# A change to a kernel

A Trainium2 kernel in raw Bass. Each change is traced through the code before it is run; then its result is given, and at the end why.

## The inputs

From the reference program:

~~~python
D_MODEL = 1024
BATCH = 1
SEQ = 512
DEPTH = 2
N_MIXERS = 2
N_A_LAYERS = (DEPTH + 1) // 2
N_B_LAYERS = DEPTH // 2
EPS = 1e-6
HG_HEADS = 6
HG_KDIM = 128
HG_VDIM = 128
HG_CHUNK = 64
HG_F = HG_HEADS * HG_KDIM
HG_V = HG_HEADS * HG_VDIM
MLA_HEADS = 6
MLA_Q_LORA = 384
MLA_KV_LORA = 256
MLA_NOPE = 128
MLA_ROPE = 64
MLA_QK = MLA_NOPE + MLA_ROPE
MLA_VDIM = 128
ROPE_THETA = 10000.0
Q_BLOCK = 128
MEM_LEN = 256
MEM_HEADS = 4
MEM_HDIM = 64
MEM_W = MEM_HEADS * MEM_HDIM
MIX_W = 768
OUT_W = MIX_W + MEM_W
HG_IN_W = 2 * HG_F + 2 * HG_V + MEM_W
MLA_IN_W = MLA_Q_LORA + MLA_KV_LORA + MLA_ROPE + MEM_W
D_FF = 2816
CONV_W = 3
DEPTH_2 = 1
CTX_LEN = 256
GRID_W = 64
W_CONV = 512
W_FNO = 512
N_FGROUPS = 4
N_HEADS = 8
HEAD_DIM = 64
W_ATTN = N_HEADS * HEAD_DIM
WIN_H = 8
WIN_W = 16
Q_BLOCK_W = 16
K_BLOCK_W = 2 * WIN_W
N_BRANCH = 3
NEG_INF = -1e30
D_IN = 4 * W_CONV + 2 * W_FNO + 4 * W_ATTN + N_BRANCH * D_MODEL
KV_LO = 4 * W_CONV + 2 * W_FNO + W_ATTN
def setup_inputs(seed=0):
    out = dict(first_inputs(seed))
    for name, value in second_inputs(seed + 1).items():
        if name != "x":
            out[name + "_2"] = value
    return out
def setup_inputs(seed=0):
    import zlib
    import numpy as np
    out = dict(_drawn_inputs(seed))
    spreads = {}
    factors = {'mix_norm_g': 3.416,
     'ffn_norm_g': 2.847,
     'mem_norm_g': 8.0,
     'mem_q_norm_g': 8.0,
     'mem_k_norm_g': 8.0,
     'conv_b': 2.941,
     'hg_lb_logits': 2.729,
     'hg_out_norm_g': 4.768,
     'mla_qa_norm_g': 8.0,
     'mla_kva_norm_g': 8.0,
     'mla_q_norm_g': 8.0,
     'mla_k_norm_g': 8.0,
     'ctx_2': 8.0,
     'c_ctx_2': 3.944,
     'norm_g_2': 5.454,
     'b_ada_2': 8.0,
     'b_in_2': 8.0,
     'b_conv_2': 64.0,
     'rpb_2': 200.0,
     'w_br_c_2': 2.769}
    for name, (base, spread) in spreads.items():
        noise = np.random.default_rng([zlib.crc32(name.encode()), seed]).standard_normal(out[name].shape)
        drawn = base * np.exp(spread * noise) if base else spread * noise
        out[name] = __import__('jax').numpy.asarray(drawn.astype(out[name].dtype))
    for name, factor in factors.items():
        out[name] = (out[name] * factor).astype(out[name].dtype)
    return out
~~~

## The kernel

This version passes the check below. Parts that the changes do not touch are left out, as marked.

~~~python
from contextlib import ExitStack
import numpy as np
import concourse.bass as bass
from concourse import mybir
from concourse.alu_op_type import AluOpType as ALU
F32, F32R, U32, I32 = mybir.dt.float32, mybir.dt.float32r, mybir.dt.uint32, mybir.dt.int32
ACT = mybir.ActivationFunctionType
AX = mybir.AxisListType.X
P, T, D, KC = 128, 512, 1024, 8
NMEM = 256
FF = 2816
FC = FF // P
HH = 6
# ... lines 14 to 21 left out
S_O0 = S_Z0B + 7
S_U0 = S_O0 + 4
S_D0 = S_U0 + 22
S_Z1 = S_D0 + 16
S_UQ = S_Z1 + 4
S_UKV = S_UQ + 3
S_O1 = S_UKV + 3
S_U1 = S_O1 + 4
S_D1 = S_U1 + 22
# ... lines 31 to 47 left out
for _name, _c in VEC:
    VOFF[_name] = _n
# ... lines 50 to 56 stand in the diff
    _n += _c
NC = _n
NC0 = COFF["b64"]
TWO_PI = 2 * np.pi
# ... lines 61 to 64 left out
class Chain:
    def __init__(self, eng, sem):
        self.eng, self.sem, self.n = eng, sem, 0
    def __call__(self, ins):
        self.n += 1
        ins.then_inc(self.sem, 1)
        self.eng.wait_ge(self.sem, self.n)
def build(nc, dr, out):
    KB = 1024
    base = 16512
    RAW, WHI, WLO, HR, XT, CONST, SCR, WORK = (base + KB * k for k in (0, 16, 32, 48, 80, 96, 106, 118))
    def at(name, off, shape, dt=F32):
        return nc.alloc_sbuf_tensor_at(name, shape, dt, offset=off)
# ... lines 78 to 80 left out
    hh = at("hh", HR, [P, KC, T], F32R)
    hl = at("hl", HR + 16 * KB, [P, KC, T], F32R)
    xT = at("xT", XT, [P, KC, T])
    con = at("con", CONST, [P, NC])
# ... lines 85 to 91 stand in the diff
    sqacc, rstd = scr[:, 0, :], scr[:, 1, :]
    tb = [scr[:, 2, :], scr[:, 3, :]]
    def w(name, kb, shape, dt=F32):
        return at(name, WORK + int(kb * KB), shape, dt)
# ... lines 96 to 104 left out
    hq, hk, hb, hgate = (w(n, k, [P, HH, T]) for n, k in (("hq", 0), ("hk", 12), ("hb", 24), ("hgate", 36)))
    hv = w("hv", 48, [P, 4, HH * P])
    hA = w("hA", 60, [P, HH, T])
    qm0 = w("qm0", 72, [P, 2, T])
    km0 = w("km0", 84, [P, 2, NMEM])
# ... lines 110 to 115 stand in the diff
    z1 = w("z1", 0, [P, 8, T])
    mqn, mqr, mkn, mkr = (w("mqn", 16, [P, HH, T]), w("mqr", 28, [P, 3, T]), w("mkn", 34, [P, HH, T]),
                          w("mkr", 46, [P, 3, T]))
    mv = w("mv", 52, [P, 4, HH * P])
    cosT, sinT = w("cosT", 64, [P, T]), w("sinT", 66, [P, T])
# ... lines 121 to 126 stand in the diff
    wq, wk, wcz, wvr = (w(n, k, [P, 4, T]) for n, k in (("wq", 0), ("wk", 8), ("wcz", 16), ("wvr", 24)))
    vtok = w("vtok", 32, [P, 8, T])
# ... lines 129 to 154 left out
    ps = nc.alloc_psum_tensor("ps", [P, 8, T], F32)
    def cc(name, a=0, n=None):
        return con[:, COFF[name] + a:COFF[name] + a + (n or dict(CON)[name])]
    def vv(name, j=0, n=1):
        return vec[:, VOFF[name] + j:VOFF[name] + j + n]
# ... lines 160 to 166 left out
    with ExitStack() as ctx:
        def sem(name):
            return ctx.enter_context(nc.semaphore(name))
        raw_ready = [sem("raw_ready0"), sem("raw_ready1")]
        hi_ready, lo_ready = sem("hi_ready"), sem("lo_ready")
        used = sem("used")
        emptied = sem("emptied")
        x_in, v_in, c_in, k_in, m_in = (sem(n) for n in ("x_in", "v_in", "c_in", "k_in", "m_in"))
# ... lines 175 to 180 stand in the diff
        f_acc, f_tap, f_conv, f_silu, f_g, f_hi, f_lo = (sem(n) for n in ("f_acc", "f_tap", "f_conv", "f_silu", "f_g", "f_hi", "f_lo"))
        g_act, g_dve = sem("g_act"), sem("g_dve")
        lv_k, lv_q, lv_t, lv_mm, lv_cp = (sem(n) for n in ("lv_k", "lv_q", "lv_t", "lv_mm", "lv_cp"))
        st_tr, st_tc, st_kv, st_s = (sem(n) for n in ("st_tr", "st_tc", "st_kv", "st_s"))
        ho_mm, ho_cp = sem("ho_mm"), sem("ho_cp")
        ada_in = [sem(f"ada_in{i}") for i in range(3)]
        ada_used, ada_cs, ada_row, ada_t, mod_ready = (sem(n) for n in ("ada_used", "ada_cs", "ada_row", "ada_t", "mod_ready"))
        sc_ready, mx_ready, ex_ready, pn_ready, tp_ready, pt_ready, pv_done, o_read = (
            sem(n) for n in ("sc_ready", "mx_ready", "ex_ready", "pn_ready", "tp_ready", "pt_ready", "pv_done", "o_read"))
        bm_ready, ctx_used = sem("bm_ready"), sem("ctx_used")
        w_sc, w_mx, w_ex, w_pn, w_tp, w_pt, w_pv, w_o = (
            sem(n) for n in ("w_sc", "w_mx", "w_ex", "w_pn", "w_tp", "w_pt", "w_pv", "w_o"))
        pos_in, rp_d, rp_a, rot_mm, rot_rd, kq_ready = (sem(n) for n in ("pos_in", "rp_d", "rp_a", "rot_mm", "rot_rd", "kq_ready"))
        q_act = sem("q_act")
        ctx_in, b_in, dft_in = sem("ctx_in"), sem("b_in"), sem("dft_in")
        vt_c, vt_tr, vt_ev = sem("vt_c"), sem("vt_tr"), sem("vt_ev")
        df_mm, df_ev, df_w = sem("df_mm"), sem("df_ev"), sem("df_w")
        half_used, half_taken = sem("half_used"), sem("half_taken")
        y_tr, y_ev, out_done = sem("y_tr"), sem("y_ev"), sem("out_done")
        block = ctx.enter_context(nc.Block())
# ... lines 201 to 212 stand in the diff
        Q_BF = Q_BA + 4
        Q_M2 = Q_BF + 4
        A_M0, A_MLA, A_M1 = 0, 16, 40
        G_M0, G_MLA, G_M1 = 0, 2, 8
# ... lines 217 to 240 left out
        def _(sp):
# ... lines 242 to 247 left out
            def load_many(s0, n, dram):
                wd = dram.shape[2]
                i0 = 0
# ... lines 251 to 253 left out
                with sp.Fori(0, (n - i0) // 2) as i:
                    for u in range(2):
                        s = s0 + i0 + u
                        src = dram[bass.ds(2 * i + (i0 + u), 1), :, :].rearrange("a p n -> (a p) n")
                        sp.wait_ge(lo_ready, 2 * i + (s - 1))
# ... lines 259 to 268 left out
        def _(pe):
            mm = nc.tensor.matmul
            def three(o, wsl, asl, K, moving_w=False):
                for k in range(K):
                    for n, (a, b) in enumerate(((0, 0), (0, 1), (1, 0))):
                        l, r = (wsl(a, k), asl(b, k)) if not moving_w else (asl(b, k), wsl(a, k))
                        last = mm(o, l, r, start=(k == 0 and n == 0), stop=(k == K - 1 and n == 2))
                return last
            def wv(par, cols, width=256, off=0, n=P):
# ... lines 278 to 297 stand in the diff
                        body((S + 1) % 2).then_inc(used, 1)
                        i0 = 2
                elif i0:
                    pe.wait_ge(lo_ready, S + 1)
                    body(S % 2).then_inc(used, 1)
                m = (n - i0) // 2
                if m == 0:
                    return
                if m == 1:
                    for u in range(2):
                        s = S + i0 + u
                        pe.wait_ge(emptied, max(s - lead, S - 1 if early else S))
                        pe.wait_ge(lo_ready, s + 1)
                        body(s % 2).then_inc(used, 1)
                    return
                with pe.Fori(0, m) as i:
                    for u in range(2):
                        s = S + i0 + u
                        pe.wait_ge(emptied, 2 * i + (s - lead))
                        pe.wait_ge(lo_ready, 2 * i + (s + 1))
                        body(s % 2).then_inc(used, 1)
            def plain(par, act=None, K=8):
                a = act or hv_()
                for b in range(2):
                    last = three(ps[:, 2 * par + b, :], wv(par, 256, off=b * P), a, K)
                return last
# ... lines 324 to 339 left out
            def norm_sum(n):
                pe.wait_ge(sq_added, 8 * n + 7)
# ... lines 342 to 354 stand in the diff
            def mid_slot(s):
                if s > 1:
                    pe.wait_ge(emptied, s - 1)
                pe.wait_ge(lo_ready, s + 1)
                plain(s % 2).then_inc(used, 1)
# ... lines 360 to 371 left out
            mm(ps[:, 4, 0:NMEM], cc("ones"), msq[:, 2, :], start=True, stop=True).then_inc(sum_ready, 1)
# ... lines 373 to 476 left out
            def attention(kind, U0, G0, scores, pv, ready=None):
                us = units(kind)
                for n in range(len(us) + 3):
                    if n < len(us):
                        u = U0 + n
                        if n == 0 and ready:
                            ready()
                        if u >= 3:
                            pe.wait_ge(ex_ready, u - 2)
                        scores(n, 4 + u % 3).then_inc(sc_ready, 1)
                    if 2 <= n < len(us) + 2:
                        u = U0 + n - 2
                        pe.wait_ge(pn_ready, u + 1)
                        if u >= 2:
                            pe.wait_ge(pt_ready, u - 1)
                        b = (7, 3)[u % 2]
                        for j in range(us[n - 2][0]):
                            last = nc.tensor.transpose(ps[:, b, j * P:(j + 1) * P], prs[kind][:, u % 3, j * P:(j + 1) * P], cc("ident"))
                        last.then_inc(tp_ready, 1)
                    if n >= 3 and us[n - 3][2]:
                        g = G0 + us[n - 3][1]
                        pe.wait_ge(pt_ready, U0 + n - 2)
                        if g >= 2:
                            pe.wait_ge(*OREAD[g - 2])
                        pv(us[n - 3][1], g % 2).then_inc(pv_done, 1)
            OREAD = [(t_ready, q + 1) for q in (*range(Q_Y0 + 6, Q_Y0 + 8), *range(Q_Y1, Q_Y1 + 8))]
            prs = {"mem": pr0, "mla": pr1}
            def mem_attention(l, q, kmm, vmm):
# ... lines 505 to 514 left out
                prs["mem"] = (pr0, pr1)[l]
                r = (H_QM0, H_QM1)[l]
# ... lines 517 to 526 stand in the diff
                        s = S_D + 2 * n
                        pe.wait_ge(emptied, 4 * i + (s - 2))
                        for hf in range(2):
                            pe.wait_ge(lo_ready, 4 * i + (s + hf + 1))
                            if n == 0 and hf == 1:
                                pe.wait_ge(f_lo, 22 * layer + 22)
                            par = (s + hf) % 2
                            for k in range(11):
                                for m, (a, b) in enumerate(((0, 0), (0, 1), (1, 0))):
                                    last = mm(ps[:, 4 + n, :], (whi, wlo)[a][:, par, k * P:(k + 1) * P],
# ... lines 537 to 545 stand in the diff
            def uq(par):
                for b in range(3):
                    last = three(ps[:, uq_bank(par, b), :], wv(par, 384, off=b * P), hv_(), 3)
                return last
            slot_loop(S_UQ, 3, uq)
            pe.wait_ge(split_done, Q_C1 + 5)
            def ukv(par):
                b0 = ukv_bank(par)
# ... lines 554 to 563 left out
            def rotate(n, x):
                if n:
                    pe.wait_ge(rot_rd, n)
                mm(ps[:, 6, :], cc("rot"), x, start=True, stop=True).then_inc(rot_mm, 1)
            pe.wait_ge(kq_ready, 1)
            pe.wait_ge(emptied, S_O1)
            rotate(0, z1[:, 5, :])
            def k_sums(h):
# ... lines 572 to 575 left out
                mm(ps[:, 4 + r % 2, :], *half(0, sqk[:])(0), start=False, stop=True).then_inc(hn_mm, HN_IN[r])
# ... lines 577 to 595 left out
            def mla_pv(h, b):
                for i in range(4):
                    t = slice(i * P, (i + 1) * P)
                    for j in range(i + 1):
                        last = mm(ps[:, b, t], mv[:, j, h * P:(h + 1) * P], pt1[h % 2][:, j, t], start=(j == 0), stop=(j == i))
# ... lines 601 to 609 stand in the diff
                    pe.wait_ge(ev, 12 + n - 1)
                for j in range(4):
# ... lines 612 to 620 left out
            pe.wait_ge(lo_ready, S_QKV + 3)
            pe.wait_ge(emptied, S_QKV + 1)
            plain(S_QKV % 2).then_inc(used, 1)
            pe.wait_ge(msq_added, 16)
            mm(ps[:, 6, 0:NMEM], cc("ones"), csq[:, 2, :], start=True, stop=True).then_inc(sum_ready, 1)
            def kv_ctx(par):
                pe.wait_ge(split_done, Q_CTX + 8)
# ... lines 628 to 631 left out
            for s in (S_QKV + 3, S_QKV + 4):
                pe.wait_ge(emptied, s - 1)
                pe.wait_ge(lo_ready, s + 1)
                plain(s % 2)
                kv_ctx(s % 2).then_inc(used, 1)
# ... lines 637 to 756 left out
        def _(pool):
# ... lines 758 to 794 left out
            def bias(p):
                cb, hp = p // 4, p % 4
                off = (0, -8, -8, -16)[cb] + 16
# ... lines 798 to 814 left out
        def _(act):
# ... lines 816 to 826 left out
            act.dma_start(mtok[:], dr["mem"].rearrange("a (t p) d -> p (a t) d", p=P)).then_inc(m_in, 16)
            load_ada(1)
            load_ada(2)
            def conv(s, i=None, step=2):
                k = 0 if i is None else i
                h = step // 2
                if s >= 2 or i is not None:
                    act.wait_ge(used, k * step + (s - 1))
                act.wait_ge(raw_ready[s % 2], k * (16 * h) + 16 * (s // 2 + 1))
                wd = DSLOT if i is None and (S_D0 <= s < S_Z1 or S_D1 <= s < S_QKV) else SLOT
                A(whi[:, s % 2, 0:wd], wraw[:, s % 2, 0:wd], ACT.Copy).then_inc(hi_ready, 1)
# ... lines 838 to 841 left out
            def hi(dst, src=None, wd=T):
                q = state["q"]
# ... lines 844 to 849 stand in the diff
                    i = 8 * n + k
                    if i >= 2:
                        act.wait_ge(sq_added, i - 1)
                    A(tb[k % 2], xT[:, k, :], ACT.Square).then_inc(sq_ready, 1)
            def rnorm(i, src, dst, scale, eps):
                act.wait_ge(sum_ready, i + 1)
                link(A(dst, src, ACT.Ln, bias=eps, scale=scale))
                A(dst, dst, ACT.Exp, scale=-0.5).then_inc(rstd_ready, 1)
            act.wait_ge(v_in, 16)
            A(cs, vv("cc", 0, 16), ACT.Silu).then_inc(ada_cs, 1)
# ... lines 860 to 899 left out
            def hn_ln(r, scale, eps):
# ... lines 901 to 904 left out
                A(rst(r), rst(r), ACT.Exp, scale=-0.5).then_inc(hn_rstd, 1)
            def hn_pipe(items):
                for n in range(len(items) + 1):
                    if n < len(items):
                        items[n][1]()
                    if n:
                        r, _, scale, eps, then = items[n - 1]
# ... lines 912 to 927 left out
            for n in range(HH):
                act.wait_ge(st_tr, n + 1)
                A(hkT[:, n, 0:3, :], ps[:, n % 2, 0:3 * P].rearrange("p (c k) -> p c k", k=P), ACT.Copy).then_inc(st_tc, 1)
            act.wait_ge(emptied, S_O0)
# ... lines 932 to 941 stand in the diff
                        u = U0 + n
                        wd = us[n][0] * P
                        act.wait_ge(mx_ready, u + 1)
                        if u >= 3:
                            act.wait_ge(tp_ready, u - 2)
                        A(prb[:, u % 3, 0:wd], ps[:, 4 + u % 3, 0:wd], ACT.Exp, bias=nmx[:, u % 4:u % 4 + 1],
                          accum_out=sm[:, u % 4:u % 4 + 1]).then_inc(ex_ready, 1)
                    if 2 <= n < len(us) + 2:
                        m = n - 2
                        u = U0 + m
                        act.wait_ge(tp_ready, u + 1)
                        w_ = pvbuf(m)
                        if w_:
# ... lines 955 to 970 stand in the diff
                    conv_upto(S + j + 1)
                    for k in (2 * j, 2 * j + 1):
                        i = 8 * n + k
                        if k == 6:
# ... lines 975 to 992 stand in the diff
                        par = s % 2
# ... lines 994 to 999 stand in the diff
                              scale=vec[:, bass.ds(2 * i + wc, 1)]).then_inc(f_acc, 1)
                        act.wait_ge(f_conv, 2 * i + (b0 + u + 1))
                        A(scr[:, 2 * u, :], scr[:, 2 * u, :], ACT.Silu).then_inc(f_silu, 1)
                        act.wait_ge(f_g, 2 * i + (b0 + u + 1))
# ... lines 1004 to 1026 stand in the diff
                A(dst[:], posf[:, j, :], ACT.Sin).then_inc(rp_a, 1)
            nc.scalar.preload_act_table_set("natural_log_exp_and_others")
            for s in range(S_Z1 + 3, S_UQ + 1):
                conv_upto(s)
            hn_sq_(H_C1, [(lambda j=j: act.wait_ge(emptied, S_Z1 + j // 2 + 1), z1[:, j, :]) for j in range(3)])
            hn_sq_(H_C1 + 1, [(lambda j=j: act.wait_ge(emptied, S_Z1 + 3), z1[:, 3 + j, :]) for j in range(2)])
# ... lines 1033 to 1041 left out
            act.wait_ge(emptied, S_O1)
            act.wait_ge(split_done, Q_C1 + 5)
# ... lines 1044 to 1053 left out
            def m_squares(j):
                act.wait_ge(hn_mm, HN_AT[H_QM1 + j - 1])
                A(sqbuf(H_QM1 + j), z1[:, 6 + j, :], ACT.Square).then_inc(hn_sq, 1)
            hn_pipe([(H_Q1 + h, lambda h=h: q_squares(h), 1.0, cc("e192"), None) for h in range(HH)] +
                    [(H_K1 + h, lambda h=h: k_squares(h), 1.0 / 192, cc("e1"), None) for h in range(HH)] +
                    [(H_QM1 + j, lambda j=j: m_squares(j), 1.0, cc("e64"), None) for j in range(2)])
            def mla_evac(m, b):
                h, i = m // 4, m % 4
# ... lines 1062 to 1074 stand in the diff
            act.wait_ge(used, S_QKV)
            act.dma_start(ctok[:], dr["ctx"].rearrange("a (t p) d -> p (a t) d", p=P)).then_inc(ctx_in, 16)
            rnorm(5, ps[:, 7, :], rstd, 1.0 / D, cc("e1"))
# ... lines 1078 to 1155 left out
            for n in range(8):
                g, q = n // 2, n % 2
                act.wait_ge(df_mm, n + 1)
                A(xc[:, 2 * q:2 * q + 2, g, :], ps[:, 4 + n % 2, :].rearrange("p (a b) -> p a b", b=256), ACT.Copy,
                  scale=1.0 / 256).then_inc(df_ev, 1)
# ... lines 1161 to 1184 left out
        def _(dve):
            V = nc.vector
            TT, TS, STT = V.tensor_tensor, V.tensor_scalar, V.scalar_tensor_tensor
# ... lines 1188 to 1196 left out
            def split(emit, dh, dl, src=None, wd=T):
                q = state["q"]
                t = (src if src is not None else tb[q % 2])[:, 0:wd]
                if q >= 2:
                    dve.wait_ge(split_done, q - 1)
                emit(t).then_inc(t_ready, 1)
                state["q"] += 1
                flush()
                state["pend"] = (q, t, dh, dl)
            def add_sq(n, k):
                i = 8 * n + k
                dve.wait_ge(sq_ready, i + 1)
                if k == 7:
                    dve.wait_ge(sq_added, i)
                    dve.sem_inc(sq_added, 1)
                elif k:
                    dve.wait_ge(sq_added, i)
                    TT(sqacc, sqacc, tb[k % 2], ALU.add).then_inc(sq_added, 1)
                else:
                    V.tensor_copy(sqacc, tb[k % 2]).then_inc(sq_added, 1)
            def add_msq(buf, n, k):
# ... lines 1218 to 1222 left out
                else:
                    V.tensor_copy(buf[:, 2, :], buf[:, k % 2, :]).then_inc(msq_added, 1)
            for n in range(8):
                dve.wait_ge(tr, n + 1)
                V.tensor_copy(xT[:, n, :], ps[:, 4 + n % 2, :]).then_inc(ev, 1)
# ... lines 1228 to 1233 stand in the diff
                    split(lambda t: STT(out=t, in0=xT[:, k, :], scalar=vv(g, k), in1=rstd, op0=ALU.mult, op1=ALU.mult),
                          hh[:, k, :], hl[:, k, :])
                flush()
            norm_h(1, "mix0")
            def empty(s):
                dve.wait_ge(used, s + 1)
            def bank(s, b):
                return ps[:, 2 * (s % 2) + b, :]
            def copy(dst, src):
                return TS(dst, src, 1.0, None, ALU.mult)
# ... lines 1244 to 1323 left out
            for k in range(8):
                for hf in range(2):
                    dve.wait_ge(lv_mm, 2 * k + hf + 1)
                    if k == 0:
# ... lines 1328 to 1332 left out
                        STT(out=q, in0=q, scalar=SC, in1=hb[:, 3 * hf:3 * hf + 3, :], op0=ALU.mult, op1=ALU.mult).then_inc(lv_q, 1)
# ... lines 1334 to 1343 left out
                    V.copy_predicated(dst, msk.unsqueeze(1).to_broadcast([P, 12, n, h]), src).then_inc(lv_cp, 1)
# ... lines 1345 to 1348 left out
            for n in range(HH):
# ... lines 1350 to 1357 left out
                    if c < 2:
                        link(ins)
# ... lines 1360 to 1366 stand in the diff
                if h >= 1:
                    hn_apply(H_HG + h - 1, [(hA[:, h - 1, :], hA[:, h - 1, :], vv("hgo"))])
# ... lines 1369 to 1376 left out
            def attention(kind, U0, G0, prb, consume):
                us = units(kind)
                for n in range(len(us) + 4):
                    if n < len(us):
                        u = U0 + n
                        wd = us[n][0] * P
                        dve.wait_ge(sc_ready, u + 1)
                        V.tensor_reduce(nmx[:, u % 4:u % 4 + 1], ps[:, 4 + u % 3, 0:wd], AX, ALU.max,
                                        negate=True).then_inc(mx_ready, 1)
                    if 1 <= n < len(us) + 1:
                        u = U0 + n - 1
                        wd = us[n - 1][0] * P
                        dve.wait_ge(ex_ready, u + 1)
                        link(V.reciprocal(rc[:, u % 4:u % 4 + 1], sm[:, u % 4:u % 4 + 1]))
                        x = prb[:, u % 3, 0:wd]
                        TS(x, x, rc[:, u % 4:u % 4 + 1], None, ALU.mult).then_inc(pn_ready, 1)
                    if n >= 4 and us[n - 4][2]:
# ... lines 1394 to 1404 stand in the diff
                dve.wait_ge(sq_ready, sq_count[s])
# ... lines 1406 to 1412 stand in the diff
                        return TT(x, x, bank(s, k % 2), ALU.add)
                    return STT(out=x, in0=bank(s, k % 2), scalar=gate(k), in1=x, op0=ALU.mult, op1=ALU.add)
                for j in range(3):
                    empty(S + j)
                    update(S + j, 2 * j)
# ... lines 1418 to 1439 stand in the diff
                        par = s % 2
# ... lines 1441 to 1446 stand in the diff
                        dve.wait_ge(f_acc, 4 * i + (n + 1))
                        tap(a, pa, 1, cw + 44 + u, f_tap)
# ... lines 1449 to 1454 left out
                        dve.wait_ge(f_silu, 2 * i + (b0 + u + 1))
                        dve.wait_ge(emptied, 2 * i + (s + 1))
                        TT(a, a, b, ALU.mult).then_inc(f_g, 1)
                        dve.wait_ge(f_hi, 2 * i + (b0 + u + 1))
# ... lines 1459 to 1477 stand in the diff
            link(TS(ang, ang, cc("inv"), None, ALU.mult))
            for j in range(2):
# ... lines 1480 to 1482 left out
                link(STT(out=r_, in0=n_, scalar=-C1, in1=ang, op0=ALU.mult, op1=ALU.add))
                link(STT(out=r_, in0=n_, scalar=-C2, in1=r_, op0=ALU.mult, op1=ALU.add))
                link(STT(out=r_, in0=n_, scalar=-C3, in1=r_, op0=ALU.mult, op1=ALU.add))
# ... lines 1486 to 1495 stand in the diff
                for j in range(nn):
                    split(lambda t: STT(out=t, in0=z1[:, c0 + j, :], scalar=vv(g, j), in1=rst(H_C1 + r), op0=ALU.mult, op1=ALU.mult),
                          hh[:, c0 + j, :], hl[:, c0 + j, :])
                flush()
                dve.wait_ge(split_done, state["q"])
# ... lines 1501 to 1503 left out
            TS(z1[:, 5, :], z1[:, 5, :], vv("knr"), None, ALU.mult).then_inc(kq_ready, 1)
# ... lines 1505 to 1510 left out
            for s in range(S_UKV, S_O1):
                p, b0 = s - S_UKV, ukv_bank(s % 2)
# ... lines 1513 to 1526 left out
            for n in range(2 * HH):
# ... lines 1528 to 1537 left out
                STT(out=x[:, h, :], in0=x[:, h, :], scalar=vv(g), in1=rst(r), op0=ALU.mult, op1=ALU.mult).then_inc(hn_done, 1)
                if n in (2, 4, 6):
# ... lines 1540 to 1551 stand in the diff
                dve.wait_ge(rstd_ready, i)
                for k in range(8):
# ... lines 1554 to 1559 left out
            def ctx_in_half(half):
                for n in (2 * half, 2 * half + 1):
                    dve.wait_ge(tr, 12 + n + 1)
                    V.tensor_copy(ctxT[:, 2 * n:2 * n + 2, :].rearrange("p a b -> p (a b)"), ps[:, 4 + n % 2, :]).then_inc(ev, 1)
# ... lines 1564 to 1747 left out
    return slots(np.concatenate([x, y], axis=2).reshape(-1, 2 * n * P), 8, 256)
# ... lines 1749 to 1752 left out
def constants():
# ... lines 1754 to 1762 left out
    c["causal"][:] = np.where(i[None, :] <= i[:, None], 0, NEG)
    for cb in range(4):
        q = cb * 16 + i % 16
# ... lines 1766 to 1772 stand in the diff
        c["lvl"][:, 64 * l:64 * l + 64] = i[:, None] // h == 2 * (t // h)[None, :]
    c["inv"][:, 0] = np.float32(10000.0) ** (-(i % 32).astype(np.float32) / np.float32(32))
    c["e1"][:], c["e64"][:], c["e192"][:] = EPS, 64 * EPS, 192 * EPS
    return np.concatenate([c[n] for n, _ in CON], axis=1)
# ... lines 1777 to 1836 left out
~~~

## The check

Each version is built for the chip and then run in the instruction-level simulator with its race detector on. The run must end, and the outputs must be finite and agree with the reference within bounds. A version can fail by a data race, a semaphore race, a deadlock, NaN or inf, wrong values, a read of memory that it has not written, or a refusal by the build. The simulator fills memory that was never written with NaN and refuses most reads of bytes that still belong to an earlier tile.

## Change 1, to the kernel above

~~~diff
--- before.py
+++ after.py
@@ -50,7 +50,7 @@
     _n += _c
 NV = _n
 CON = [("ones", 128), ("ident", 128), ("inv", 1), ("e1", 1), ("e64", 1), ("e192", 1), ("b64", 128), ("rot", 128), ("causal", 128), ("winmask", 128),
-       ("scan", 512), ("lvl", 448)]
+       ("lvl", 448)]
 COFF, _n = {}, 0
 for _name, _c in CON:
     COFF[_name] = _n
@@ -85,7 +85,8 @@
     vec = at("vec", CONST + 4 * ((NC + 7) // 8 * 8), [P, NV])
     so = CONST + 4 * ((NC + 7) // 8 * 8) + 4 * ((NV + 7) // 8 * 8)
     small = at("small", so, [P, 176])
-    assert so + 176 * 4 <= SCR, so + 176 * 4 - SCR
+    rstdn = at("rstdn", so + 176 * 4, [P, T])
+    assert so + 176 * 4 + 2 * KB <= SCR, so + 176 * 4 + 2 * KB - SCR
     scr = at("scr", SCR, [P, 4, T])
     km1 = at("km1", SCR + 8 * KB, [P, 2, NMEM])
     vm1 = at("vm1", SCR + 10 * KB, [P, 2, NMEM])
@@ -110,6 +111,7 @@
     vm0 = w("vm0", 86, [P, 2, NMEM])
     hkT = hk[:].rearrange("p h (c k) -> p h c k", k=P)
     hS = w("hS", 24, [P, 3, HH, P])
+    oh0, ol0 = w("oh0", 36, [P, KC, T], F32R), w("ol0", 60, [P, KC, T], F32R)
     gh = w("gh", 0, [P, FC, T], F32R)
     gl = w("gl", 44, [P, FC, T], F32R)
     pr0, pt0 = w("pr0", 0, [P, 3, T]), [w("pt00", 12, [P, 4, T]), w("pt01", 24, [P, 4, T])]
@@ -121,6 +123,7 @@
     pr1, pt1 = w("pr1", 68, [P, 3, T]), [w("pt10", 0, [P, 4, T]), w("pt11", 74, [P, 4, T])]
     kr0 = w("kr0", 82, [P, T])
     rtmp = w("rtmp", 84, [P, 2, T])
+    oh1, ol1 = w("oh1", 16, [P, KC, T], F32R), w("ol1", 34, [P, KC, T], F32R)
     posi = w("posi", 68, [P, T], I32)
     posf = w("posf", 70, [P, 2, T])
     sqr, sqk = w("sqr", 0, [P, 2, T]), w("sqk", 4, [P, T])
@@ -175,6 +178,7 @@
         tr, ev = sem("tr"), sem("ev")
         sq_ready, sq_added, sum_ready, rstd_ready = sem("sq_ready"), sem("sq_added"), sem("sum_ready"), sem("rstd_ready")
         msq_ready, msq_added = sem("msq_ready"), sem("msq_added")
+        nx_hi, nx_lo, f_sc = sem("nx_hi"), sem("nx_lo"), sem("f_sc")
         t_ready, thi_ready, split_done = sem("t_ready"), sem("thi_ready"), sem("split_done")
         yn_ready, hn_sq, hn_mm, hn_rstd, hn_done = (sem(n) for n in ("yn_ready", "hn_sq", "hn_mm", "hn_rstd", "hn_done"))
         ch_act, ch_dve = sem("ch_act"), sem("ch_dve")
@@ -201,12 +205,9 @@
         Q_H0 = 0
         Q_MEM = Q_H0 + 8
         Q_Y0 = Q_MEM + 16
-        Q_F0 = Q_Y0 + 8
-        Q_H1 = Q_F0 + 8
-        Q_C1 = Q_H1 + 8
+        Q_C1 = Q_Y0 + 8
         Q_Y1 = Q_C1 + 5
-        Q_F1 = Q_Y1 + 8
-        Q_H2 = Q_F1 + 8
+        Q_H2 = Q_Y1 + 8
         Q_CTX = Q_H2 + 8
         Q_BC = Q_CTX + 8
         Q_BA = Q_BC + 4
@@ -278,20 +279,31 @@
                 return lambda a, k: (whi, wlo)[a][:, par, k * cols + off:k * cols + off + n]
             def hv_(k0=0):
                 return lambda a, k: (hh, hl)[a][:, k0 + k, :]
-            def first_slot(S, q):
+            def first_slot(S, q, ready=split_done, xh=hh, xl=hl):
                 pe.wait_ge(lo_ready, S + 1)
                 for k in range(8):
-                    pe.wait_ge(split_done, q + k + 1)
+                    pe.wait_ge(ready, q + k + 1)
                     for b in range(2):
                         o, w_ = ps[:, 2 * (S % 2) + b, :], wv(S % 2, 256, off=b * P)
-                        mm(o, w_(0, k), hh[:, k, :], start=(k == 0), stop=False)
-                        mm(o, w_(0, k), hl[:, k, :], start=False, stop=False)
-                        last = mm(o, w_(1, k), hh[:, k, :], start=False, stop=(k == 7))
+                        mm(o, w_(0, k), xh[:, k, :], start=(k == 0), stop=False)
+                        mm(o, w_(0, k), xl[:, k, :], start=False, stop=False)
+                        last = mm(o, w_(1, k), xh[:, k, :], start=False, stop=(k == 7))
                 last.then_inc(used, 1)
-            def slot_loop(S, n, body, lead=1, q=None, early=False):
-                pe.wait_ge(emptied, S - 1 if early else S)
+            def raw_slot(S, nx, n, free):
+                pe.wait_ge(emptied, free)
+                first_slot(S, 8 * nx, nx_lo)
+                norm_sum(n)
+            def slot_loop(S, n, body, lead=1, q=None, early=False, raw=None):
+                if raw is None:
+                    pe.wait_ge(emptied, S - 1 if early else S)
                 i0 = n % 2
-                if q is not None:
+                if raw is not None:
+                    raw_slot(S, *raw)
+                    pe.wait_ge(emptied, S)
+                    pe.wait_ge(lo_ready, S + 2)
+                    body((S + 1) % 2).then_inc(used, 1)
+                    i0 = 2
+                elif q is not None:
                     first_slot(S, q)
                     if not i0:
                         pe.wait_ge(lo_ready, S + 2)
@@ -342,13 +354,18 @@
                 mm(ps[:, 7, :], cc("ones"), sqacc, start=True, stop=False)
                 pe.wait_ge(sq_ready, 8 * n + 8)
                 mm(ps[:, 7, :], cc("ones"), tb[1], start=False, stop=True).then_inc(sum_ready, 1)
-            def out_slots(S, q, early=False):
-                slot_loop(S, 3, plain, q=q, early=early)
+            def out_slots(S, q, early=False, xh=hh, xl=hl):
+                def body(par):
+                    return plain(par, lambda a, k: (xh, xl)[a][:, k, :])
+                pe.wait_ge(emptied, S - 1 if early else S)
+                first_slot(S, q, xh=xh, xl=xl)
+                slot_loop(S + 1, 2, body, early=early)
                 s = S + 3
                 pe.wait_ge(emptied, s - 1)
                 pe.wait_ge(lo_ready, s + 1)
                 for b in range(2):
-                    three(ps[:, 2 * (s % 2) + b, :], wv(s % 2, 256, off=b * P), hv_(), 8).then_inc((half_used, used)[b], 1)
+                    three(ps[:, 2 * (s % 2) + b, :], wv(s % 2, 256, off=b * P),
+                          lambda a, k: (xh, xl)[a][:, k, :], 8).then_inc((half_used, used)[b], 1)
             norm_sum(0)
             pe.wait_ge(ada_cs, 1)
             ada_slot(0)
@@ -517,10 +534,9 @@
                 attention("mem", (A_M0, A_M1)[l], (G_M0, G_M1)[l], scores, pv, lambda: pe.wait_ge(hn_done, r + 2))
             pts = [pt0, pt1]
             mem_attention(0, qm0, km0, vm0)
-            out_slots(S_O0, Q_Y0)
-            norm_sum(1)
-            def ffn(S_U, S_D, q, layer):
-                slot_loop(S_U, 22, plain, q=q)
+            out_slots(S_O0, Q_Y0, xh=oh0, xl=ol0)
+            def ffn(S_U, S_D, layer):
+                slot_loop(S_U, 22, plain, raw=(2 * layer, 2 * layer + 1, S_U - 1))
                 pe.wait_ge(f_lo, 22 * layer + 11)
                 with pe.Fori(0, 4) as i:
                     for n in range(2):
@@ -537,9 +553,8 @@
                                               (gh, gl)[b][:, 11 * hf + k, :],
                                               start=(hf == 0 and k == 0 and m == 0), stop=(hf == 1 and k == 10 and m == 2))
                             last.then_inc(used, 1)
-            ffn(S_U0, S_D0, Q_F0, 0)
-            norm_sum(2)
-            slot_loop(S_Z1, 4, plain, q=Q_H1)
+            ffn(S_U0, S_D0, 0)
+            slot_loop(S_Z1, 4, plain, raw=(1, 2, S_Z1 - 2))
             hn_sums(H_C1, [whole("ones")] * 3)
             hn_sums(H_C1 + 1, [whole("ones")] * 2)
             pe.wait_ge(split_done, Q_C1 + 3)
@@ -601,9 +616,8 @@
                 return last
             attention("mla", A_MLA, G_MLA, mla_scores, mla_pv, lambda: pe.wait_ge(hn_done, H_QM1 + 2))
             mem_attention(1, z1[:, 6:8, :], km1, vm1)
-            out_slots(S_O1, Q_Y1)
-            norm_sum(3)
-            ffn(S_U1, S_D1, Q_F1, 1)
+            out_slots(S_O1, Q_Y1, xh=oh1, xl=ol1)
+            ffn(S_U1, S_D1, 1)
             norm_sum(4)
             def ctx_tr(n):
                 if n >= 2:
@@ -844,6 +858,8 @@
                 act.wait_ge(t_ready, q + 1)
                 A(dst, (src if src is not None else tb[q % 2])[:, 0:wd], ACT.Copy).then_inc(thi_ready, 1)
                 state["q"] += 1
+            def hi_x(g, k):
+                A(hh[:, k, :], xT[:, k, :], ACT.Copy, scale=vv(g, k)).then_inc(nx_hi, 1)
             def squares(n, wait, ks=range(8)):
                 for k in ks:
                     wait(k)
@@ -932,10 +948,10 @@
             A(hgate[:], hgate[:], ACT.Silu).then_inc(g_act, 1)
             nc.scalar.preload_act_table_set("natural_log_exp_and_others")
             hn_pipe([(H_HG + h, lambda h=h: hn_sq_(H_HG + h, [(lambda: act.wait_ge(ho_cp, h + 1), hA[:, h, :])]), 1.0 / P, cc("e1"),
-                      (lambda h=h: hi(hh[:, h - 1, :])) if h else None) for h in range(HH)] +
+                      (lambda h=h: hi(oh0[:, h - 1, :])) if h else None) for h in range(HH)] +
                     [(H_QM0 + j, lambda j=j: hn_sq_(H_QM0 + j, [(None, qm0[:, j, :])]), 1.0, cc("e64"),
-                      None if j else lambda: hi(hh[:, 5, :])) for j in range(2)])
-            def attention(kind, U0, G0, prb, evac, pvbuf, chunk=None):
+                      None if j else lambda: hi(oh0[:, 5, :])) for j in range(2)])
+            def attention(kind, U0, G0, prb, evac, pvbuf, xh, chunk):
                 us = units(kind)
                 for n in range(len(us) + 4):
                     if n < len(us):
@@ -955,16 +971,16 @@
                             act.wait_ge(pv_done, w_)
                         dst, src = evac(m, ps[:, (7, 3)[u % 2], :])
                         A(dst, src, ACT.Copy).then_inc(pt_ready, 1)
-                    if chunk is not None and n >= 4 and us[n - 4][2]:
-                        hi(hh[:, chunk + us[n - 4][1], :])
+                    if n >= 4 and us[n - 4][2]:
+                        hi(xh[:, chunk + us[n - 4][1], :])
             def mem_att(l):
                 def evac(m, b):
                     h, tt = m // 4, m % 4
                     return (pt0, pt1)[l][h % 2][:, 0:2, tt * P:(tt + 1) * P], b[:, 0:256].rearrange("p (c t) -> p c t", t=P)
                 G = (G_M0, G_M1)[l]
-                attention("mem", (A_M0, A_M1)[l], G, (pr0, pr1)[l], evac, lambda m: G + 1 if m >= 8 else G, 6)
+                attention("mem", (A_M0, A_M1)[l], G, (pr0, pr1)[l], evac, lambda m: G + 1 if m >= 8 else G, (oh0, oh1)[l], 6)
             mem_att(0)
-            def out_proj(S, n):
+            def out_proj(S, n, g=None):
                 conv_upto(S + 1)
                 conv_upto(S + 2)
                 for j in range(4):
@@ -975,18 +991,19 @@
                             act.wait_ge(half_taken, n // 2 + 1)
                         else:
                             act.wait_ge(emptied, S + j + 1)
+                        if g:
+                            hi_x(g, k)
                         act.wait_ge(sq_added, i - 1)
                         A(tb[k % 2], xT[:, k, :], ACT.Square).then_inc(sq_ready, 1)
                 state["conv"] += S + 5 < NS
-            out_proj(S_O0, 1)
+            out_proj(S_O0, 1, "ffn0")
             nc.scalar.preload_act_table_set("natural_log_exp_and_others")
-            rnorm(2, ps[:, 7, :], rstd, 1.0 / D, cc("e1"))
-            for k in range(8):
-                hi(hh[:, k, :])
+            rnorm(2, ps[:, 7, :], rstdn[:], 1.0 / D, cc("e1"))
             def ffn_up(S, layer):
                 cw, cb = VOFF[f"cw{layer}"], VOFF[f"cb{layer}"]
                 b0 = 22 * layer
                 conv_upto(S + 1)
+                act.wait_ge(hi_ready, S + 2)
                 with act.Fori(0, 11) as i:
                     for u in range(2):
                         s = S + u
@@ -994,6 +1011,7 @@
                         conv(s + 2, i)
                         act.wait_ge(f_lo, 2 * i + b0)
                         for ab in range(2):
+                            act.wait_ge(f_sc, 4 * i + (2 * b0 + 2 * u + ab + 1))
                             col = cb + 22 * ab + u
                             wc = cw + 88 + 22 * ab + u
                             A(scr[:, 2 * u + ab, :], ps[:, 2 * par + ab, :], ACT.Identity, bias=vec[:, bass.ds(2 * i + col, 1)],
@@ -1004,23 +1022,24 @@
                         A(gh[:].rearrange("p c t -> p (c t)")[:, bass.ds((2 * i + u) * T, T)], scr[:, 2 * u, :],
                           ACT.Copy).then_inc(f_hi, 1)
                 state["conv"] = S + 24
-            def ffn_down(S, n):
+            def ffn_down(S, n, g=None):
                 for k in range(8):
                     for j in (1, 2):
                         conv_upto(S + 2 * k + j)
                     act.wait_ge(emptied, S + 2 * k + 2)
+                    if g:
+                        hi_x(g, k)
                     i = 8 * n + k
                     act.wait_ge(sq_added, i - 1)
                     A(tb[k % 2], xT[:, k, :], ACT.Square).then_inc(sq_ready, 1)
                 state["conv"] += 1
             ffn_up(S_U0, 0)
-            ffn_down(S_D0, 2)
+            ffn_down(S_D0, 2, "mix1")
             act.wait_ge(used, S_Z1)
             act.dma_start(posi[:], bass.AP(tensor=dr["pos"].tensor, offset=0, ap=[[0, P], [1, T]])).then_inc(pos_in, 16)
             nc.scalar.preload_act_table_set("natural_log_exp_and_others")
-            rnorm(3, ps[:, 7, :], rstd, 1.0 / D, cc("e1"))
-            for k in range(8):
-                hi(hh[:, k, :])
+            rnorm(3, ps[:, 7, :], rstdn[:], 1.0 / D, cc("e1"))
+            act.wait_ge(hi_ready, S_Z1 + 2)
             conv_upto(S_Z1 + 2)
             for j, dst in enumerate((sinT, cosT)):
                 act.wait_ge(rp_d, j + 1)
@@ -1062,13 +1081,11 @@
                 n = i + 1
                 return pt1[h % 2][:, 0:n, i * P:(i + 1) * P], b[:, 0:n * P].rearrange("p (c t) -> p c t", t=P)
             act.wait_ge(hn_done, H_QM1 + 2)
-            attention("mla", A_MLA, G_MLA, pr1, mla_evac, lambda m: G_MLA + m // 4 - 1 if m >= 8 else G_MLA, 0)
+            attention("mla", A_MLA, G_MLA, pr1, mla_evac, lambda m: G_MLA + m // 4 - 1 if m >= 8 else G_MLA, oh1, 0)
             act.wait_ge(pv_done, G_MLA + 6)
             mem_att(1)
-            out_proj(S_O1, 3)
-            rnorm(4, ps[:, 7, :], rstd, 1.0 / D, cc("e1"))
-            for k in range(8):
-                hi(hh[:, k, :])
+            out_proj(S_O1, 3, "ffn1")
+            rnorm(4, ps[:, 7, :], rstdn[:], 1.0 / D, cc("e1"))
             ffn_up(S_U1, 1)
             ffn_down(S_D1, 4)
             nc.scalar.preload_act_table_set("natural_log_exp_and_others")
@@ -1228,6 +1245,10 @@
                 if n >= 1:
                     add_sq(0, n - 1)
             add_sq(0, 7)
+            def lo_x(nx, g, k):
+                dve.wait_ge(nx_hi, 8 * nx + k + 1)
+                STT(out=hl[:, k, :], in0=xT[:, k, :], scalar=vv(g, k), in1=hh[:, k, :].bitcast(F32),
+                    op0=ALU.mult, op1=ALU.subtract).then_inc(nx_lo, 1)
             def norm_h(i, g):
                 dve.wait_ge(rstd_ready, i)
                 for k in range(8):
@@ -1360,7 +1381,7 @@
                 ins.then_inc(st_s, 1)
             dve.wait_ge(g_act, 4)
             def gated(h):
-                split(lambda t: TT(t, hA[:, h, :], hgate[:, h, :], ALU.mult), hh[:, h, :], hl[:, h, :])
+                split(lambda t: TT(t, hA[:, h, :], hgate[:, h, :], ALU.mult), oh0[:, h, :], ol0[:, h, :])
             for h in range(HH):
                 dve.wait_ge(ho_mm, h + 1)
                 V.tensor_copy(hA[:, h, :], ps[:, h % 2, :]).then_inc(ho_cp, 1)
@@ -1394,11 +1415,11 @@
                         g = us[n - 4][1]
                         dve.wait_ge(pv_done, G0 + g + 1)
                         consume(g, (G0 + g) % 2)
-            def take(c):
+            def take(c, xh, xl):
                 def f(g, b):
-                    split(lambda t: copy(t, ps[:, b, :]), hh[:, c + g, :], hl[:, c + g, :])
+                    split(lambda t: copy(t, ps[:, b, :]), xh[:, c + g, :], xl[:, c + g, :])
                 return f
-            attention("mem", A_M0, G_M0, pr0, take(6))
+            attention("mem", A_M0, G_M0, pr0, take(6, oh0, ol0))
             flush()
             def round_slot(s):
                 dve.wait_ge(used, s - 1)
@@ -1406,7 +1427,11 @@
                 dve.wait_ge(raw_ready[s % 2], 16 * (s // 2 + 1))
                 V.tensor_copy(whi[:, s % 2, :], wraw[:, s % 2, :]).then_inc(hi_ready, 1)
             sq_count = {S_O0 + 5: 16, S_D0 + 17: 24, S_O1 + 5: 32, S_D1 + 17: 40}
-            def out_proj(S, n, gate=None):
+            def out_proj(S, n, gate=None, nx=None, g=None):
+                def use(k):
+                    if g:
+                        lo_x(nx, g, k)
+                    add_sq(n, k)
                 def update(s, k):
                     x = xT[:, k, :]
                     if gate is None:
@@ -1418,22 +1443,22 @@
                     update(S + j, 2 * j + 1).then_inc(emptied, 1)
                     for k in (2 * j - 2, 2 * j - 1):
                         if k >= 0:
-                            add_sq(n, k)
+                            use(k)
                 for k in (4, 5):
-                    add_sq(n, k)
+                    use(k)
                 dve.wait_ge(half_used, n // 2 + 1)
                 update(S + 3, 6).then_inc(half_taken, 1)
-                add_sq(n, 6)
+                use(6)
                 empty(S + 3)
                 update(S + 3, 7).then_inc(emptied, 1)
-                add_sq(n, 7)
+                use(7)
                 if S + 5 < NS:
                     round_slot(S + 5)
-            out_proj(S_O0, 1)
-            norm_h(3, "ffn0")
+            out_proj(S_O0, 1, nx=0, g="ffn0")
             def ffn_up(S, layer):
                 cw = VOFF[f"cw{layer}"]
                 b0 = 22 * layer
+                dve.wait_ge(rstd_ready, 2 * layer + 3)
                 with dve.Fori(0, 11) as i:
                     for u in range(2):
                         s = S + u
@@ -1441,6 +1466,9 @@
                         n = 2 * b0 + 2 * u
                         a, b = scr[:, 2 * u, :], scr[:, 2 * u + 1, :]
                         pa, pb = ps[:, 2 * par, :], ps[:, 2 * par + 1, :]
+                        dve.wait_ge(used, 2 * i + (s + 1))
+                        TT(pa, pa, rstdn[:], ALU.mult).then_inc(f_sc, 1)
+                        TT(pb, pb, rstdn[:], ALU.mult).then_inc(f_sc, 1)
                         def tap(dst, src, d, col, sm_):
                             STT(out=dst[:, d:T], in0=src[:, 0:T - d], scalar=vec[:, bass.ds(2 * i + col, 1)], in1=dst[:, d:T],
                                 op0=ALU.mult, op1=ALU.add).then_inc(sm_, 1)
@@ -1459,19 +1487,22 @@
                         sl_ = bass.ds((2 * i + u) * T, T)
                         TT(gl[:].rearrange("p c t -> p (c t)")[:, sl_], a,
                            gh[:].rearrange("p c t -> p (c t)")[:, sl_].bitcast(F32), ALU.subtract).then_inc(f_lo, 1)
-            def ffn_down(S, n):
+            def ffn_down(S, n, nx=None, g=None):
+                def use(k):
+                    if g:
+                        lo_x(nx, g, k)
+                    add_sq(n, k)
                 dve.wait_ge(f_lo, 22 * (n // 2))
                 for k in range(8):
                     empty(S + 2 * k + 1)
                     x = xT[:, k, :]
                     TT(x, x, ps[:, 4 + k % 2, :], ALU.add).then_inc(emptied, 2)
                     if k:
-                        add_sq(n, k - 1)
-                add_sq(n, 7)
+                        use(k - 1)
+                use(7)
                 round_slot(S + 17)
             ffn_up(S_U0, 0)
-            ffn_down(S_D0, 2)
-            norm_h(4, "mix1")
+            ffn_down(S_D0, 2, 1, "mix1")
             dve.wait_ge(pos_in, 16)
             link(V.tensor_copy(rtmp[:, 0, :], posi[:]))
             ang = rtmp[:, 0, :]
@@ -1486,10 +1517,11 @@
                 if j:
                     link(TS(r_, r_, float(np.pi / 2), None, ALU.add))
                 TS(r_, r_, 3.1415925, -3.1415925, ALU.min, ALU.max).then_inc(rp_d, 1)
+            dve.wait_ge(rstd_ready, 4)
             for s in range(S_Z1, S_UQ):
                 empty(s)
                 for b in range(2):
-                    last = V.tensor_copy(z1[:, 2 * (s - S_Z1) + b, :], bank(s, b))
+                    last = TT(z1[:, 2 * (s - S_Z1) + b, :], bank(s, b), rstdn[:], ALU.mult)
                 last.then_inc(emptied, 1)
             for r, (c0, nn, g) in enumerate(((0, 3, "qa"), (3, 2, "kva"))):
                 dve.wait_ge(hn_rstd, H_C1 + r + 1)
@@ -1540,12 +1572,11 @@
                     rope(mqr[:, n // 2 - 1, :], mqr[:, n // 2 - 1, :], n // 2)
             for j in range(2):
                 hn_apply(H_QM1 + j, [(z1[:, 6 + j, :], z1[:, 6 + j, :], vv("mq1"))])
-            attention("mla", A_MLA, G_MLA, pr1, take(0))
+            attention("mla", A_MLA, G_MLA, pr1, take(0, oh1, ol1))
             flush()
-            attention("mem", A_M1, G_M1, pr1, take(6))
+            attention("mem", A_M1, G_M1, pr1, take(6, oh1, ol1))
             flush()
-            out_proj(S_O1, 3)
-            norm_h(5, "ffn1")
+            out_proj(S_O1, 3, nx=2, g="ffn1")
             ffn_up(S_U1, 1)
             ffn_down(S_D1, 4)
             def norm_mod(i, src, rs, K, c, dh, dl, wd):
@@ -1766,7 +1797,6 @@
         lo = np.clip(q - 8, 0, 48)
         kc = KCS[cb] + np.arange(32)
         c["winmask"][:, cb * 32:(cb + 1) * 32] = np.where((kc >= lo[:, None]) & (kc < lo[:, None] + 16), 0, NEG)
-    c["scan"][:] = (np.arange(T) % P != 0)
     for l in range(7):
         h = 64 >> l
         t = np.arange(64)
~~~

### Trace

1. Hunks in order.
- CON: drops "scan" (512 columns).
- New `rstdn` [P,T] after `small`.
- New aliases `oh0`/`ol0` (WORK+36, +60) and `oh1`/`ol1` (+16, +34).
- Semaphores `nx_hi`, `nx_lo`, `f_sc`. `Q_F0`, `Q_H1`, `Q_F1` go.
- PE: `first_slot` gains ready/xh/xl. `raw_slot` is new, `slot_loop` gains raw, and `out_slots` is rebuilt. `norm_sum` moves after the first slot.
- ACT: `hi_x`, y halves into `oh*`, rnorm 2..4 into `rstdn`, `hi` loops removed, `hi_ready` and `f_sc` waits added.
- DVE: `lo_x`, gated/take into `oh*`/`ol*`, `norm_h` 3..5 removed, PSUM scaled by `rstdn` in `ffn_up`, z1 scaled on evacuation.
- constants: scan fill removed.

2. Space. NC was 1732, padded to 1736: 6944 bytes. It is now 1220, padded to 1224: 4896 bytes. With `rstdn` at 2048 the sum is 6944 again, so the assert sees the old total. `ol0` ends at WORK+76 and `gl` already reaches +88. Is "scan" still named somewhere? No printed line reads `cc("scan")`. Lines 1244 to 1323 are left out, so this stays a small residual.

3. Aliases, layer 0. `oh0[:,h]` is at 36+2h, exactly `hgate[:,h]`; `ol0[:,h]` at 60+2h is `hA[:,h]`. The split emits t = hA*hgate into `tb`, then `t_ready`. ACT waits `t_ready` q+1 before writing `oh0[:,h]`, and the low half comes later on DVE. For h=0 and h=5 the slots match one to one, so `hA[:,h+1]` is untouched. `oh0[:,6:8]` is 48..52, `hv`, last read by PE for ho. The ho results precede mem attention.

4. `ol0[:,6:8]` is 72..76, all of `qm0`. Is `qm0` overwritten while scores still read it? Group 0 ends at unit 7 (`G + 1 if m >= 8`). `take(6)` for g=0 waits `pv_done` at n=11, while units 12..15 (head 3) may still score. It writes only 72..74, chunk 0. With 64-wide heads, chunk 0 holds heads 0 and 1, whose scores precede that pv on PE; the Trainium skill's TensorE page states matmuls complete in program order. The score indexing itself is left out. Group 1 comes after unit 15.

5. Layer 1. `oh1[:,g]` at 16+2g is `mqn[:,g]`, `ol1[:,g]` at 34+2g is `mkn[:,g]`. Head g's four score units precede its pv. `oh1[:,6:8]` (28..32) is `mqr` and `ol1[:,6:8]` (46..50) is `mkr`, both written only in the mem phase. `pt10` 0..8, z1 chunks 6,7 at 12..16, `mv` 52..64 and `pr1` 68..74 are disjoint.

6. Split counters. DVE loses 24 splits, ACT loses 24 `hi` calls. Q_C1 = Q_Y0+8 and Q_H2 = Q_Y1+8 drop the same blocks. `OREAD` is built from Q names, so it follows.

7. hh/hl during out_proj. `hi_x(k)` runs after `emptied` S+j+1 (k=6: `half_taken`), so xT[k] is final. PE now reads `oh`, and its last hh reads ended slots ago. `lo_x` waits `nx_hi` 8nx+k+1. nx is 0,1,2 on DVE; PE uses 2*layer and 1, thresholds 8nx+1..8nx+8. In ffn_down, hh is rewritten after `emptied` S+2, later than every up slot. The inputs of `lo_x` are SBUF fp32 views with a [P,1] scalar: legal.

8. PE slots. For U0, free is S_U0-1 = S_O0+3, so slot S_O0+2, the last user of those banks, is emptied. Slot S+1 waits `emptied` S. Then i0=2 and m=10: i=0 waits S+1 for slot S+2, and i=9,u=1 handles slot S+21. Z1: free S_Z1-2 suffices since down slots use banks 4 and 5; m=1 gives slots S+2, S+3. In `out_slots` without `early`, `slot_loop(S + 1, 2)` waits `emptied` S+1 before slot S+1. Deadlock? DVE raises it after `empty(S)` and the two updates alone, with no need of slot S+1. It only costs overlap.

9. Cycle through the norm? In out_proj DVE does `use(k)`: `nx_hi` k, then `sq_ready`. ACT at k waits `emptied` and `sq_added` i-1, raised for k-2. At j=3 ACT's conv S+4 needs `used` S+3, slot S+2. PE first_slot gets k=7, then norm_sum 8n+7 and 8n+8. In ffn_down, ACT at k=7 converts S_Z1 on `used` S_Z1-1, and DVE rounds S_Z1+1 after slot S_Z1-1. No loop forms.

10. The removed `hi` loops also ordered ACT behind DVE's `round_slot`. Could ACT's next `hi_ready` increment overtake it? `act.wait_ge(hi_ready, S + 2)` stands before the loop's conv(S+2), and `S_Z1 + 2` before conv_upto(S_Z1+2). The rounded slots are S_U+1 and S_Z1+1, so the counts match. D1 is followed by the unchanged norm path.

11. rstd counts. rnorm(2),(3),(4) raise 3,4,5; DVE waits 3, 4 and 5 (2*layer+3). `rstdn` is rewritten only after the preceding layer's DVE reads feed `f_lo` or the z1 evacuation. `scr[:,0]` and `tb` are reused by ffn_up and the C1 splits: ACT has passed `sum_ready`, DVE `rstd_ready`, both after PE's reads.

12. ffn_up. DVE waits `used` 2i+s+1, multiplies pa and pb in place: one PSUM input, fp32 output, as the Trainium skill's PSUM page permits. `f_sc` per slot is 2; ACT waits 4i+2b0+2u+ab+1, giving 1,2,3,4 first, 44 last, 45 in layer 1. ACT reads pa while DVE writes pb: different banks. The tap on pa waits `f_acc`, past the scaling write. Bias and taps act on the scaled value, and the norm factor is per token, so it commutes with the product.

13. Z1. All eight z1 chunks are multiplied by `rstdn` after `rstd_ready` 4. Rope now runs before that wait, but `pos_in` follows `used` S_Z1, so gl's bytes at 68 onward are dead. Its temporaries in lines 1480-1482 are left out.

14. Forecast: the riskiest new access is `ol0[:,6]` over `qm0[:,0]`, closed by `dve.wait_ge(pv_done, G0 + g + 1)`. The next is the shared `hi_ready`, closed by the added ACT waits. No failure follows from the printed lines, so a pass is expected, with doubt left for unseen uses of "scan".

Verdict before the run: it passes the check (chance of passing: 82 in 100).

### Result

The version passed the check. It also gave the right result on a Trainium2 chip.

## Why change 1 passed

A near version failed with a semaphore race:

~~~text
SemaphoreRace: Activation (I-7308) increments semaphore 102:hi_ready from 23 to 24 and is not ordered after Pool (I-6705)'s wait for it >= 23, which can be met by DVE (I-9265) (incremented it to 23) and also by this update: on hardware the wait may pass after either.
~~~

From that version to this one:

~~~diff
--- before.py
+++ after.py
@@ -1004,4 +1004,5 @@
                 b0 = 22 * layer
                 conv_upto(S + 1)
+                act.wait_ge(hi_ready, S + 2)
                 with act.Fori(0, 11) as i:
                     for u in range(2):
@@ -1039,4 +1040,5 @@
             nc.scalar.preload_act_table_set("natural_log_exp_and_others")
             rnorm(3, ps[:, 7, :], rstdn[:], 1.0 / D, cc("e1"))
+            act.wait_ge(hi_ready, S_Z1 + 2)
             conv_upto(S_Z1 + 2)
             for j, dst in enumerate((sinT, cosT)):
~~~

The easiest break is the shared count `hi_ready`. ACT raises it for most slots, but DVE's `round_slot` raises it for slots such as `S_U0 + 1` and `S_Z1 + 1`. The removed `hi(hh[:, k, :])` loops waited on `t_ready` from `norm_h`, which DVE issued after `round_slot`. That wait ordered ACT's next increment behind DVE's.

In the near version ACT passes `rnorm(2, ...)` on PE's `sum_ready` and enters `conv(s + 2, i)`. It waits there only for `used` and `raw_ready`. The `f_sc` wait comes after the conversion. `first_slot` needs `nx_lo`, which DVE signals before `round_slot`, so `used` does not order the two either.

The message fits: DVE moves 22 to 23 (likely slot `S_U0 + 1`), ACT moves 23 to 24 (likely slot `S_U0 + 2`), and Pool's wait for 23 could be met by either. With `S_U0` at 21, inferred from those values, the added `act.wait_ge(hi_ready, S + 2)` waits for exactly 23. The rule for `hi_ready`, where each increment is 1, is that an increment which Pool's wait does not count must be ordered after that wait or after the increments that the wait counted; here ACT's was ordered after neither.

`act.wait_ge(hi_ready, S_Z1 + 2)` closes the same gap after the down slots. The printed message does not name that pair, and no run of a version lacking only this line is shown.

The trace in hindsight. The forecast was right. Step 10 decided it: it saw that the removed `hi` loops had ordered ACT behind `round_slot` and matched both added waits to the rounded slots. It gave no numeric value for `S_U0`; the near message's 23 agrees with S+2 if `S_U0` is 21.



The recounts hold: 6944 bytes on both sides, `f_sc` last at 44 then 45, 24 splits removed, the loop ending at slot S+21.

Steps 2, 4 and 13 leaned on left-out lines. The pass settles that no left-out line needs "scan" in the build. It also supports the score indexing and rope temporaries under the race detector, and the chip run gave right values.

To carry over. When a change removes a block of cross-engine handshakes, list each semaphore that two engines increment and check that the next increment by one engine is still ordered after the other's last, or after the waits that count it, at every place where the block stood.
